# A change to a kernel

A Trainium2 kernel in Tile. Each change is traced through the code before it is run; then its result is given, and at the end why.

## The inputs

From the reference program:

~~~python
D_MODEL = 1024
BATCH = 1
SEQ = 1024
DEPTH = 1
DEC_BATCH = 1
DEC_SEQ = 32
PAST_LEN = 1024
CHUNK = 64
GLA_HEADS = 4
GLA_DK = 128
GLA_DV = 256
GLA_KEY = GLA_HEADS * GLA_DK
GLA_VAL = GLA_HEADS * GLA_DV
GLA_RANK = 16
GLA_TAU = 16.0
CONV_DIM = D_MODEL
CONV_W = 3
D_FF = -(-8 * D_MODEL // (3 * 256)) * 256
N_MOD = 6
EPS = 1e-6
IN_SIZES = (GLA_KEY, GLA_KEY, GLA_VAL, GLA_VAL, GLA_RANK, CONV_DIM, CONV_DIM, CONV_DIM, D_MODEL, D_MODEL)
IN_DIM = sum(IN_SIZES)
kernel_name = 'streaming_gla_shortconv_hybrid'
_drawn_inputs = setup_inputs
def setup_inputs(seed: int = 0) -> dict:
    key = jax.random.key(seed)
    ks = jax.random.split(key, 24)
    f32 = jnp.float32
    D = D_MODEL
    def nrm(k, shape, scale):
        return jax.random.normal(k, shape, f32) * scale
    return {
        'x_prompt': nrm(ks[0], (BATCH, SEQ, D), 1.0),
        'x_sample': nrm(ks[1], (DEC_BATCH, DEC_SEQ, D), 1.0),
        'c_prompt': nrm(ks[2], (BATCH, D), 1.0),
        'c_sample': nrm(ks[3], (DEC_BATCH, D), 1.0),
        'state_gla': nrm(ks[4], (DEPTH, DEC_BATCH, GLA_HEADS, GLA_DK, GLA_DV), 0.5),
        'cache_conv': nrm(ks[5], (DEPTH, DEC_BATCH, CONV_W - 1, CONV_DIM), 1.0),
        'w_mod': nrm(ks[6], (DEPTH, D, N_MOD * D), 0.5 * D ** -0.5),
        'b_mod': nrm(ks[7], (DEPTH, N_MOD * D), 0.02),
        'norm1_g': 1.0 + nrm(ks[8], (DEPTH, D), 0.02),
        'w_in': nrm(ks[9], (DEPTH, D, IN_DIM), D ** -0.5),
        'w_alpha': nrm(ks[10], (DEPTH, GLA_RANK, GLA_KEY), GLA_RANK ** -0.5),
        'b_alpha': nrm(ks[11], (DEPTH, GLA_KEY), 0.02),
        'gla_norm_g': 1.0 + nrm(ks[12], (DEPTH, GLA_DV), 0.02),
        'w_gla_out': nrm(ks[13], (DEPTH, GLA_VAL, D), GLA_VAL ** -0.5),
        'conv_w': nrm(ks[14], (DEPTH, CONV_W, CONV_DIM), CONV_W ** -0.5),
        'conv_b': nrm(ks[15], (DEPTH, CONV_DIM), 0.02),
        'w_conv_out': nrm(ks[16], (DEPTH, CONV_DIM, D), CONV_DIM ** -0.5),
        'w_o': nrm(ks[17], (DEPTH, D, D), D ** -0.5),
        'norm2_g': 1.0 + nrm(ks[18], (DEPTH, D), 0.02),
        'w_ffn_in': nrm(ks[19], (DEPTH, D, 2 * D_FF), D ** -0.5),
        'w_ffn_out': nrm(ks[20], (DEPTH, D_FF, D), D_FF ** -0.5),
        'norm_f_g': 1.0 + nrm(ks[21], (D,), 0.02),
    }
def setup_inputs(seed=0):
    import zlib
    import numpy as np
    out = dict(_drawn_inputs(seed))
    spreads = {}
    factors = {'b_alpha': 5.162, 'gla_norm_g': 8.0, 'conv_b': 8.0, 'norm2_g': 5.624, 'norm_f_g': 2.766}
    for name, (base, spread) in spreads.items():
        noise = np.random.default_rng([zlib.crc32(name.encode()), seed]).standard_normal(out[name].shape)
        drawn = base * np.exp(spread * noise) if base else spread * noise
        out[name] = __import__('jax').numpy.asarray(drawn.astype(out[name].dtype))
    for name, factor in factors.items():
        out[name] = (out[name] * factor).astype(out[name].dtype)
    return out
~~~

## The kernel

This version passes the check below. Parts that the changes do not touch are left out, as marked.

~~~python
from contextlib import ExitStack
import concourse.bass as bass
import concourse.tile as tile
from concourse import mybir
from concourse._compat import with_exitstack
F32 = mybir.dt.float32
F32R = mybir.dt.float32r
U8 = mybir.dt.uint8
AF = mybir.ActivationFunctionType
ALU = mybir.AluOpType
P = 128
D = 1024
KT = D // P
S = 1024
DS = 32
T = S + DS
NB = 3
BO = (0, 384, 768, T)
BW = 384
H = 4
DK = 128
DV = 256
RANK = 16
DFF = 2816
FT = DFF // P
EPS = 1e-6
QSCALE = DK ** -0.5
ITAU = 1.0 / 16.0
LEVELS = (64, 32, 16, 8, 4, 2, 1)
PARTS = (5, 5, 6, 6)
DVE_ADD = (5,)
KKB = 3
VSB = 1
EBB = 2
NRM = 5
DGL = 4
SSETS = 1
DTB = 1
ORDER2 = "p0 p1 p2 p3 p4 p5 p6 p7 s0 s1 w0 s2 s3 w1 s4 h0 h1 h2 s5 h3 s6 h4 s7 h5 h6 h7 c1".split()
W_LO = ('dve', 'pool')
W1_LO = ('pool', 'dve', 'pool', 'pool')
ORDER = "x0 w0 c0 m0 x1 c1 m1 x2 w1 x3 c2 m2 x4 w2 w3 g0 c4 c3 g1 x5 m3 m4 x6 x7 s0 s1 g2 g3 c5 m5 c7 c6 m6 g4 m7 g5 g6 g7".split()
Q0, K0, G0, CB0, CC0, CH0, GA0, GB0 = 0, 4, 8, 16, 24, 32, 40, 48
def blk(b):
    return slice(BO[b], BO[b + 1])
def wd(b):
    return BO[b + 1] - BO[b]
def segs(b):
    lo, hi = BO[b], BO[b + 1]
    if hi <= S:
        return [(lo, hi, 0)]
    return [(lo, S, 0), (S, hi, 1)]
# ... lines 53 to 81 left out
):
    nc = tc.nc
    const = ctx.enter_context(tc.tile_pool(name="const", bufs=1))
    wp = ctx.enter_context(tc.tile_pool(name="wp", bufs=2))
    r1 = ctx.enter_context(tc.tile_pool(name="r1", bufs=16))
    psm = ctx.enter_context(tc.tile_pool(name="psm", bufs=4, space=bass.MemoryType.PSUM))
    psx = ctx.enter_context(tc.tile_pool(name="psx", bufs=4, space=bass.MemoryType.PSUM))
    dram = ctx.enter_context(tc.tile_pool(name="dram", bufs=1, space=bass.MemoryType.DRAM))
    def f(t):
        return t.bitcast(F32)
    q_d = dram.tile([P, H, T], F32, name="q_d")
    k_d = dram.tile([P, H, T], F32, name="k_d")
    b_d = dram.tile([P, H, T], F32, name="b_d")
    v_d = dram.tile([T, H * DV], F32, name="v_d")
    o_d = dram.tile([P, 2 * H, T], F32, name="o_d")
    c_d = [dram.tile([P, T], F32, name=f"c_d{j}") for j in range(KT)]
    mg_d = [dram.tile([P, T], F32, name=f"mg_d{j}") for j in range(KT)]
    sb_d = [dram.tile([P, T], F32, name=f"sb_d{j}") for j in range(KT)]
    ident = const.tile([P, P], F32, name="ident")
    ones = const.tile([P, P], F32, name="ones")
    masks = const.tile([P, 2 * len(LEVELS) + 1, P], U8, name="masks")
    epst = const.tile([P, 1], F32, name="epst")
    bmod = const.tile([P, 48], F32, name="bmod")
    ngs = const.tile([P, 3, KT], F32, name="ngs")
    glag = const.tile([P, 2], F32, name="glag")
    convp = const.tile([P, 4, KT], F32, name="convp")
    balpha = const.tile([P, H], F32, name="balpha")
    mods = const.tile([P, 2, 48], F32, name="mods")
    cco = const.tile([P, 2, KT, 2], F32, name="cco")
    nc.vector.memset(ones, 1.0)
    nc.vector.memset(epst, EPS)
    def mm(ps, lhsT, rhs, start, stop):
        nc.tensor.matmul(ps, lhsT, rhs, start=start, stop=stop)
    def split(raw, hi, lo, hi_eng="act", lo_eng="pool"):
        if hi_eng == "act":
            nc.scalar.copy(hi, raw)
        else:
            nc.vector.tensor_copy(hi, raw)
        if lo_eng == "pool":
            nc.gpsimd.tensor_tensor(lo, raw, f(hi), op=ALU.subtract)
        else:
            nc.vector.tensor_tensor(lo, raw, f(hi), op=ALU.subtract)
    uid = [0]
    def nm(s):
        uid[0] += 1
        return f"{s}_{uid[0]}"
    pin = [False]
    def load(dst, src):
        ins = nc.sync.dma_start(dst, src)
        if pin[0]:
            tc.keep_in_program_order(ins)
    def load_w(ap, nk=KT, w=P, hi_eng="act", lo_eng="pool", raw=None, hl=None):
        if raw is None:
            raw = wp.tile([P, nk, w], F32, tag="raw", name=nm("raw"), bufs=2)
        if hl is None:
            hi = wp.tile([P, nk, w], F32R, tag="whi", name=nm("whi"), bufs=3)
            lo = wp.tile([P, nk, w], F32R, tag="wlo", name=nm("wlo"), bufs=3)
        else:
            hi, lo = hl
        load(raw, ap)
        split(raw, hi, lo, hi_eng, lo_eng)
        return hi, lo
    def gemm_block(ps, w, act, b, ks):
        hi, lo = w
        n = len(ks)
        for i, k in enumerate(ks):
            ah, al = act[k]
            mm(ps[:, : wd(b)], hi[:, k, :], ah[:, blk(b)], i == 0, False)
            mm(ps[:, : wd(b)], hi[:, k, :], al[:, blk(b)], False, False)
            mm(ps[:, : wd(b)], lo[:, k, :], ah[:, blk(b)], False, i == n - 1)
    def gemm(w, act, evac, nk=KT, blocks=range(NB)):
        for b in blocks:
            ps = psm.tile([P, 512], F32, tag="m", name=nm("ps"))
            gemm_block(ps, w, act, b, list(range(nk)))
            evac(b, ps[:, : wd(b)])
    with tc.tile_pool(name="p1", bufs=1) as p1:
        SL = "s"
        NSL = 9
        cb = p1.tile([P, 2, D], F32, name="cb")
        b1 = const.tile([P, KT], F32, name="b1")
        am1 = const.tile([P, 2, KT], F32, name="am1")
        am2 = const.tile([P, 2, KT], F32, name="am2")
# ... lines 164 to 166 left out
        warm = p1.tile([P, 1], F32, name="warm")
        nc.scalar.activation(warm, epst, AF.Sqrt)
        nc.vector.tensor_scalar(b1, bmod[:, 8:16], 1.0, None, op0=ALU.add)
        def cond(s):
            if s:
                load(cb[:, s, :], c_row[:, s * D : (s + 1) * D].to_broadcast([P, D]))
                return
            crow = p1.tile([1, D], F32, tag="wm", name=nm("crow"), bufs=5)
            load(crow, c_row[:, s * D : (s + 1) * D])
            for i in range(2):
                ps = psm.tile([P, 512], F32, tag="m", name=nm("pscb"))
                mm(ps, ones[0:1, :], crow[:, i * 512 : (i + 1) * 512], True, True)
                nc.vector.tensor_copy(cb[:, s, i * 512 : (i + 1) * 512], ps)
        pin[0] = True
        cond(0)
        def mod_tile(j, s=None):
            wm = p1.tile([P, D], F32, tag="wm", name=nm("wm"), bufs=5)
            load(wm, w_modT[j])
            for st in (0, 1) if s is None else (s,):
                junk = p1.tile([P, D], F32, tag="junk", name=nm("junk"), bufs=1)
                nc.vector.tensor_tensor_reduce(
                    junk, wm, cb[:, st, :], 1.0, 0.0, ALU.mult, ALU.add, mods[:, st, j : j + 1]
                )
        def scale_col(k, s):
            mod_tile(8 + k, s)
            nc.vector.tensor_scalar(
                am1[:, s, k : k + 1], mods[:, s, 8 + k : 9 + k], b1[:, k : k + 1], ngs[:, 0, k : k + 1],
                op0=ALU.add, op1=ALU.mult,
            )
        def shift_col(k, s):
            mod_tile(k, s)
            nc.vector.tensor_tensor(mods[:, s, k : k + 1], mods[:, s, k : k + 1], bmod[:, k : k + 1], op=ALU.add)
        HW = BO[2]
        xs, sqs, xm, ws = [], [], [], []
        ssq0 = p1.tile([P, T], F32, tag="sq", name="ssq0", bufs=4)
        def load_x(k):
            x = p1.tile([P, T], F32, tag=SL, name=f"x{k}", bufs=NSL)
            load(x, xT[k])
            xs.append(x)
            if k == 0:
                nc.scalar.activation(ssq0, x, AF.Square)
                sqs.append(ssq0)
                return
            sq = p1.tile([P, T], F32, tag="sq", name=nm("sq"), bufs=4)
            nc.scalar.activation(sq, x, AF.Square)
            (nc.vector if k in DVE_ADD else nc.gpsimd).tensor_tensor(ssq0, ssq0, sq, op=ALU.add)
        def scaled(k):
            hi, lo = (r1.tile([P, HW], F32R, tag="r1", name=nm("xm")) for _ in range(2))
            nc.scalar.activation(hi, xs[k][:, :HW], AF.Copy, scale=am1[:, 0, k : k + 1])
            nc.vector.scalar_tensor_tensor(
                lo, xs[k][:, :HW], am1[:, 0, k : k + 1], f(hi), op0=ALU.mult, op1=ALU.subtract
            )
            xm.append((hi, lo))
        def kmajor(pss, w3, act, k):
            ah, al = act
            for (i, b), t in pss.items():
                hi, lo = w3[i]
                ps = t[:, : wd(b)]
                mm(ps, hi[:, k, :], ah[:, blk(b)], k == 0, False)
                mm(ps, hi[:, k, :], al[:, blk(b)], False, False)
                mm(ps, lo[:, k, :], ah[:, blk(b)], False, k == KT - 1)
        def banks(keys):
            return {(i, b): ((psm, psx)[b]).tile([P, 512], F32, tag="mx"[b], name=nm("psk")) for i, b in keys}
        msc = p1.tile([P, 9], F32, name="msc")
        nc.gpsimd.memset(msc, 1.0)
        rstds = []
        def sums():
            psq = psx.tile([P, 512], F32, tag="x", name="psq")
            for c in range(9):
                n = min(P, T - c * P)
                for i, sq in enumerate(sqs):
                    mm(psq[:n, c : c + 1], sq[:, c * P : c * P + n], ones[:, 0:1], i == 0, i == len(sqs) - 1)
            nc.scalar.activation(msc[:, 0:8], psq[:, 0:8], AF.Sqrt, bias=epst, scale=1.0 / D)
            nc.scalar.activation(msc[:DS, 8:9], psq[:DS, 8:9], AF.Sqrt, bias=epst[:DS], scale=1.0 / D)
            nc.vector.reciprocal(msc, msc)
        def spread():
            rstd = p1.tile([P, T], F32, tag="sq", name="rstd", bufs=4)
            rstds.append(rstd)
            for c0, c1 in ((0, 4), (4, 8), (8, 9)):
                psb = psx.tile([P, 512], F32, tag="x", name=nm("psb"))
                n = min(P, T - c0 * P)
                for c in range(c0, c1):
                    mm(psb[:, (c - c0) * P : (c - c0) * P + n], msc[:, c : c + 1].to_broadcast([P, P]), ident[:, :n], True, True)
                w = (c1 - c0 - 1) * P + n
                nc.scalar.copy(rstd[:, c0 * P : c0 * P + w], psb[:, :w])
        pss = banks(((0, 0), (0, 1), (1, 0), (1, 1), (2, 0), (2, 1), (3, 0)))
        for item in ORDER:
# ... lines 254 to 260 left out
            elif kind == "w":
                hl = [p1.tile([P, KT, P], F32R, name=nm("hl")) for _ in range(2)] if k == 3 else None
# ... lines 263 to 269 left out
        xsm = p1.tile([P, KT, DS], F32, name="xsm")
        hs = p1.tile([P, KT, 2, DS], F32R, name="hs")
        def modulate_sample(k):
            xr, (hi, lo) = xsm[:, k, :], h[k]
            bias, scale = mods[:, 1, k : k + 1], am1[:, 1, k : k + 1]
            nc.scalar.activation(hi[:, S:T], xr, AF.Identity, bias=bias, scale=scale)
            nc.scalar.activation(xr, xr, AF.Identity, bias=bias, scale=scale)
            nc.vector.tensor_tensor(lo[:, S:T], xr, f(hi[:, S:T]), op=ALU.subtract)
            nc.gpsimd.tensor_copy(hs[:, k, 0, :], f(hi[:, S:T]))
            nc.gpsimd.tensor_copy(hs[:, k, 1, :], f(lo[:, S:T]))
        stk = []
        for i in range(4):
            tag, bufs = ("sq", 4) if i < 3 else (SL, NSL)
            stk.append(p1.tile([P, T], F32, tag=tag, name=nm("st"), bufs=bufs))
# ... lines 284 to 286 left out
        for item in ORDER2:
# ... lines 288 to 296 left out
            else:
                hi, lo = (r1.tile([P, T + 2], F32R, tag="r1", name=nm("h")) for _ in range(2))
# ... lines 299 to 311 left out
        def evac_to(dst_d, hd, scale):
            st = p1.tile([P, T], F32, tag=SL, name=nm("st"), bufs=NSL)
            def ev(b, ps):
                nc.scalar.activation(st[:, blk(b)], ps, AF.Copy, scale=scale)
                if b == NB - 1:
                    nc.scalar.dma_start(dst_d[:, hd, :], st)
            return ev
        pss = banks(((0, 1), (1, 0), (1, 1), (2, 0), (2, 1)))
# ... lines 320 to 328 left out
        war = p1.tile([P, KT, RANK], F32, tag="wm", name="war", bufs=5)
        wa = p1.tile([P, KT, 6, RANK], F32R, name="wa")
# ... lines 331 to 335 left out
        alr = p1.tile([6 * RANK, H * DK], F32, tag="wm", name="alr", bufs=5)
        al = p1.tile([6 * RANK, H * DK], F32R, name="al")
# ... lines 338 to 349 left out
        A = p1.tile([6 * RANK, T], F32R, tag="sq", name="A", bufs=4)
        for b in range(NB):
# ... lines 352 to 354 left out
            ps = psm.tile([P, 512], F32, tag="m", name=nm("psa"))
# ... lines 356 to 365 left out
        for m0, m1 in ((0, 8), (8, 15)):
            mf = p1.tile([P, 8, P], F32, tag="wm", name=nm("mf"), bufs=5)
            nc.scalar.dma_start(mf[:, : m1 - m0, :], masks_in[:, m0:m1, :])
            nc.vector.tensor_copy(masks[:, m0:m1, :], mf[:, : m1 - m0, :])
        cm = p1.tile([P, T], F32, tag=SL, name="cm", bufs=NSL)
        nc.vector.memset(cm, 1.0)
        nc.vector.memset(cm[:, 0 : S + 1 : P], 0.0)
        def decay(hd):
            ta = p1.tile([P, T], F32, tag=SL, name=nm("ta"), bufs=NSL)
            tb = p1.tile([P, T], F32, tag=SL, name=nm("tb"), bufs=NSL)
            for b in range(NB):
                ps = psx.tile([P, 512], F32, tag="x", name=nm("psl"))
# ... lines 378 to 386 left out
            td = p1.tile([P, T], F32, tag=SL, name=nm("td"), bufs=NSL)
# ... lines 388 to 395 left out
        def some_mods(n):
            for _ in range(n):
                if later:
                    mod_tile(later.pop(0))
        def head_tail(i):
            hi, lo = load_w(w_in[K0 + i])
            st = stk[i]
            ps = psm.tile([P, 512], F32, tag="m", name=nm("ps"))
# ... lines 404 to 409 left out
            bc = p1.tile([P, 1], F32, tag="bc", name=nm("bc"), bufs=2)
# ... lines 411 to 415 left out
        def group_tail(i):
            gemm(load_w(w_in[Q0 + i]), h, evq[i], blocks=(2,))
        tails = [(group_tail, i) for i in range(2)] + [(head_tail, i) for i in range(4)]
        for hd in range(H):
            decay(hd)
            vw = []
            for half in range(2):
                raw = wp.tile([P, 4, DV], F32, tag="raw", name=nm("vraw"), bufs=2)
                hi = wp.tile([P, 4, DV], F32R, tag="whi", name=nm("vhi"), bufs=3)
                lo = wp.tile([P, 4, DV], F32R, tag="wlo", name=nm("vlo"), bufs=3)
# ... lines 426 to 428 left out
            for tt in range(9):
                n = P if tt < 8 else DS
                sl = slice(tt * P, tt * P + n)
                ps = psm.tile([P, 512], F32, tag="m", name=nm("psv"))
# ... lines 433 to 445 left out
                vst = p1.tile([P, DV], F32, tag="vst", name=nm("vst"), bufs=3)
# ... lines 447 to 462 left out
    sh2 = [mods[:, s, 24:32] for s in range(2)]
    g1c = [mods[:, s, 16:24] for s in range(2)]
    g2c = [mods[:, s, 40:48] for s in range(2)]
    with tc.tile_pool(name="gl", bufs=1) as gl:
        ones_r = gl.tile([P, P], F32R, name="ones_r")
        nc.vector.tensor_copy(ones_r, ones)
        def mview(mask_index, heads):
            return masks[:, mask_index : mask_index + 1, :].to_broadcast([P, heads, P])
        s_sb = []
        for i in range(SSETS):
            pr = []
            for ab in range(2):
                t = gl.tile([P, H, P], F32, name=f"s_sb{i}{ab}")
# ... lines 476 to 478 left out
        def gt(shape, tag, bufs, dt=F32):
            return gl.tile(shape, dt, tag=tag, name=nm(tag), bufs=bufs)
        def transpose_k(kk):
            pst = psx.tile([P, 512], F32, tag="x", name=nm("pst"))
            for hd in range(H):
                nc.tensor.transpose(pst[:, hd * P : (hd + 1) * P], kk[:, hd, :], ident)
            hi, lo = (gt([P, H, P], "kk", KKB, F32R) for _ in range(2))
            hf, lf = (t.rearrange("p h n -> p (h n)") for t in (hi, lo))
            nc.scalar.copy(hf, pst)
            nc.vector.tensor_tensor(lf, pst, f(hf), op=ALU.subtract)
            return hi, lo
        def split_v(v):
            hi, lo = gt([P, H * DV], "vhi", VSB, F32R), gt([P, H * DV], "vlo", VSB, F32R)
            split(v, hi, lo, "act", "pool")
            return hi, lo
        def state_update(old, decay, kt, v):
            new = gt([P, H, DV], "state", 1) if old is None else old
            (kh, kl), (vh, vl) = kt, v
            for hp in range(2):
                psn = psx.tile([P, 512], F32, tag="x", name=nm("psn"))
# ... lines 499 to 514 left out
        def norm_sq(psos, n):
            sq = [gt([P, 512], "nrm", NRM) for _ in range(2)]
            for hf in range(2):
                nc.scalar.activation(sq[hf][:, :n], psos[hf][:, :n], AF.Square)
            ms = sq[0][:, :n]
            nc.vector.tensor_tensor(ms, ms, sq[1][:, :n], op=ALU.add)
            hi, lo = (gt([P, 512], "nrm", NRM, F32R) for _ in range(2))
            nc.scalar.copy(hi[:, :n], ms)
            nc.gpsimd.tensor_tensor(lo[:, :n], ms, f(hi[:, :n]), op=ALU.subtract)
            return sq + [hi, lo]
        def norm_out(sq, psos, n, dsts):
            ms = sq[0][:, :n]
            pms = psx.tile([P, 512], F32, tag="x", name=nm("pms"))
# ... lines 528 to 547 left out
        def sample():
# ... lines 549 to 570 left out
                def v3(ap):
                    return ap.rearrange("p (n s) -> p n s", s=2 * m)
# ... lines 573 to 594 left out
            for w in (work[:3], work[3:]):
                yield
                for kk, qq, mi in w:
                    ps = psx.tile([P, 512], F32, tag="x", name=nm("pss"))
# ... lines 599 to 602 left out
            for hf in range(2):
                pso = psx.tile([P, 512], F32, tag="x", name=nm("psos"))
# ... lines 605 to 609 left out
            pst = psx.tile([P, 512], F32, tag="x", name=nm("psts"))
# ... lines 611 to 617 left out
            for hp in range(2):
                psn = psx.tile([P, 512], F32, tag="x", name=nm("psns"))
# ... lines 620 to 627 left out
        def load_pair(pr):
# ... lines 629 to 632 left out
            BB = gt([P, 2, H, P], "bb", 1)
# ... lines 634 to 651 left out
            def v3(ap):
                return ap.rearrange("p h (n s) -> p (h n) s", s=2 * m)
            def v4(ap):
                return ap.rearrange("p a h (n s) -> p (a h n) s", s=2 * m)
# ... lines 656 to 685 left out
        def prep_diag(pair, ab):
            Z0, Z1, _, _ = pair
            kk, qq = (Z0[:, 0], Z1[:, 1]) if ab == 0 else (Z1[:, 0], Z0[:, 1])
            prod = gt([P, 512], "nrm", NRM)
            hi, lo = (gt([P, 512], "nrm", NRM, F32R) for _ in range(2))
            nc.gpsimd.tensor_tensor(prod.rearrange("p (h n) -> p h n", h=H), kk, qq, op=ALU.mult)
            split(prod, hi, lo, "act", "pool")
            return hi, lo
        def out_chunk(v, sc, qs, state):
            psos = []
            for hf in range(2):
                pso = psx.tile([P, 512], F32, tag="x", name=nm("pso"))
                for hd in range(H):
                    po = pso[:, hd * P : (hd + 1) * P]
                    c0 = hd * DV + hf * P
                    mm(po, v[:, c0 : c0 + P], sc[:, hd, :], True, state is None)
                    if state is not None:
                        mm(po, state[:, hd, hf * P : (hf + 1) * P], qs[:, hd, :], False, True)
                psos.append(pso)
            return psos, norm_sq(psos, 512)
        def finish_chunk(psos, sq, t0):
            oT = gt([P, 2 * H, P], "oT", 1)
            norm_out(sq, psos, 512, [oT[:, hf : 2 * H : 2, :] for hf in range(2)])
            nc.scalar.dma_start(o_d[:, :, t0 : t0 + P], oT)
        def prompt():
# ... lines 711 to 714 left out
            for pr in range(npair):
                Z0, Z1, BB, vs = pair
                SS = s_sb[pr % SSETS]
                for li in range(len(LEVELS)):
# ... lines 719 to 722 left out
                    ps = psx.tile([P, 512], F32, tag="x", name=nm("pslv"))
# ... lines 724 to 732 left out
                for ab in range(2):
                    ps = psx.tile([P, 512], F32, tag="x", name=nm("psdg"))
# ... lines 735 to 752 left out
        UE = T + 4
        def csegs(b):
            out = []
            for lo in range(BO[b], BO[b + 1], P):
                hi = min(lo + P, BO[b + 1])
                def nat(t, o, lo=lo, hi=hi):
                    if lo >= S:
                        return t[:, lo + 2 + o : hi + 2 + o]
                    v = t[:, lo + o : hi + o]
                    return v[:, ::-1] if (lo // P) % 2 else v
                out.append((lo, hi, nat))
            return out
        def conv():
            for j in range(KT):
# ... lines 767 to 769 left out
                def ev_cc(b, ps, ccs=ccs):
                    nc.scalar.copy(ccs[:, blk(b)], ps)
                def ev_ch(b, ps, ccs=ccs, u=u):
                    for lo, hi, nat in csegs(b):
                        nc.vector.tensor_tensor(nat(u, 2), ps[:, lo - BO[b] : hi - BO[b]], ccs[:, lo:hi], op=ALU.mult)
# ... lines 775 to 788 left out
                def ev_cb(b, ps, acc=acc, j=j, ccs=ccs):
                    for lo, hi, nat in csegs(b):
                        nc.vector.tensor_tensor(ccs[:, lo:hi], ps[:, lo - BO[b] : hi - BO[b]], nat(acc, 0), op=ALU.mult)
                    if b == NB - 1:
                        nc.scalar.dma_start(c_d[j], ccs[:, :T])
                yield from gemm_steps(load_w(w_in[CB0 + j]), h, ev_cb)
        def gemm_steps(w, act, evac):
            for b in range(NB):
                gemm(w, act, evac, blocks=(b,))
                yield
        def gla():
            yield from sample()
            yield from prompt()
        filler = conv()
        for _ in gla():
            next(filler, None)
        for _ in filler:
            pass
        nc.scalar.dma_start(cc_out, cco.rearrange("p s j r -> p (s j r)"))
    r2 = ctx.enter_context(tc.tile_pool(name="r2", bufs=1))
    def big(i):
        tag, bufs = ("a", 12) if i < 12 else ("x", 8)
        return r2.tile([P, T], F32R, tag=tag, name=nm("g"), bufs=bufs)
    def bt(b, tag, bufs=2):
        return r2.tile([P, BW], F32, tag=tag, name=nm(tag), bufs=bufs)[:, : wd(b)]
    og = []
    for j in range(KT):
        hi, lo = big(2 * j), big(2 * j + 1)
        og.append((hi, lo))
        def ev_g(b, ps, j=j, hi=hi, lo=lo):
            o = bt(b, "o")
            nc.sync.dma_start(o, o_d[:, j, blk(b)])
            sg = bt(b, "t")
            nc.scalar.activation(sg, ps, AF.Silu)
            nc.vector.tensor_tensor(sg, sg, o, op=ALU.mult)
            split(sg, hi[:, blk(b)], lo[:, blk(b)], "act", "dve")
        gemm(load_w(w_in[G0 + j]), h, ev_g)
    def gemm2(wa, acta, eva, wb, actb, evb, hook=None):
        for b in range(NB):
            if hook is not None and b == NB - 1:
                hook()
            psa = psm.tile([P, 512], F32, tag="m", name=nm("ps"))
            gemm_block(psa, wa, acta, b, list(range(KT)))
            t = eva(b, psa[:, : wd(b)])
            psb = psm.tile([P, 512], F32, tag="m", name=nm("ps"))
            gemm_block(psb, wb, actb, b, list(range(KT)))
            evb(b, psb[:, : wd(b)], t)
    for j in range(KT):
        def ev_ga(b, ps):
            sa = bt(b, "sa")
            nc.scalar.activation(sa, ps, AF.Sigmoid)
            return sa
        def ev_ya(b, ps, sa, j=j):
            nc.vector.tensor_tensor(sa, ps, sa, op=ALU.mult)
            nc.scalar.dma_start(mg_d[j][:, blk(b)], sa)
        gemm2(load_w(w_in[GA0 + j]), h, ev_ga, load_w(w_gla_out[j]), og, ev_ya)
    cpair = []
    for j in range(KT):
        def ev_gb(b, ps, j=j):
            sb = bt(b, "sa")
            nc.scalar.activation(sb, ps, AF.Sigmoid)
            nc.scalar.dma_start(sb_d[j][:, blk(b)], sb)
        gemm(load_w(w_in[GB0 + j]), h, ev_gb)
        hi, lo = big(2 * j), big(2 * j + 1)
        for b in range(NB):
            craw = bt(b, "sq", 3)
            nc.sync.dma_start(craw, c_d[j][:, blk(b)])
            split(craw, hi[:, blk(b)], lo[:, blk(b)], "act", "pool")
        cpair.append((hi, lo))
    mp = []
    for j in range(KT):
        hi = r1.tile([P, T], F32R, tag="r1", name=nm("mhi"))
        lo = r1.tile([P, T], F32R, tag="r1", name=nm("mlo"))
        def ev_yb(b, ps, j=j, hi=hi, lo=lo):
            sb, mg = bt(b, "sm", 4), bt(b, "sm", 4)
            nc.sync.dma_start(sb, sb_d[j][:, blk(b)])
            nc.sync.dma_start(mg, mg_d[j][:, blk(b)])
            nc.vector.tensor_tensor(sb, ps, sb, op=ALU.mult)
            nc.vector.tensor_tensor(sb, sb, mg, op=ALU.add)
            split(sb, hi[:, blk(b)], lo[:, blk(b)], "act", "dve")
        gemm(load_w(w_conv_out[j]), cpair, ev_yb)
        mp.append((hi, lo))
    def add_gated(dst, src, ps, gate, j, b):
        for lo, hi, s in segs(b):
            nc.vector.scalar_tensor_tensor(
                dst[:, lo:hi], ps[:, lo - BO[b] : hi - BO[b]], gate[s][:, j : j + 1], src[:, lo - src_off(src, b) : hi - src_off(src, b)],
                op0=ALU.mult, op1=ALU.add,
            )
    def src_off(src, b):
        return BO[b] if src.shape[-1] < T else 0
    ssq, ssq_last = [None] * NB, []
    def sq_acc(x, b, first, apart=False):
        q2 = bt(b, "t")
        nc.scalar.activation(q2, x[:, blk(b)], AF.Square)
        if apart:
            ssq_last.append(q2)
        elif first:
            ssq[b] = bt(b, "sq", 3)
            nc.vector.tensor_copy(ssq[b], q2)
        else:
            nc.vector.tensor_tensor(ssq[b], ssq[b], q2, op=ALU.add)
    def inv_rms(b):
        ps = psx.tile([P, 512], F32, tag="x", name=nm("pss"))
        parts = [ssq[b]] + ssq_last
        for i, part in enumerate(parts):
            mm(ps[:, : wd(b)], ones, part, i == 0, i == len(parts) - 1)
        r = bt(b, "sq", 3)
        nc.scalar.activation(r, ps[:, : wd(b)], AF.Sqrt, bias=epst, scale=1.0 / D)
        nc.vector.reciprocal(r, r)
        return r
    h2 = []
    for k in range(KT):
        if k < 6:
            h2.append((big(0), big(0)))
        else:
            h2.append(tuple(r1.tile([P, T], F32R, tag="r1", name=nm("hh")) for _ in range(2)))
    rs2 = {}
    def norm2(b, ks):
        if b not in rs2:
            rs2[b] = inv_rms(b)
        r = rs2[b]
        for k in ks:
            hi, lo = h2[k]
            xr = bt(b, "o")
            for a0, a1, s in segs(b):
                sl = slice(a0 - BO[b], a1 - BO[b])
                sh = sh2[s][:, k : k + 1]
                nc.vector.scalar_tensor_tensor(
                    xr[:, sl], x1[k][:, a0:a1], am2[:, s, k : k + 1], r[:, sl], op0=ALU.mult, op1=ALU.mult
                )
                nc.scalar.activation(hi[:, a0:a1], xr[:, sl], AF.Identity, bias=sh)
                nc.vector.scalar_tensor_tensor(
                    lo[:, a0:a1], xr[:, sl], sh, f(hi[:, a0:a1]), op0=ALU.add, op1=ALU.subtract
                )
    x1 = [r2.tile([P, T], F32, tag="x", name=nm("x1"), bufs=8) for _ in range(KT)]
    for pb in range(NB):
        for j in range(KT):
            def ev_o(b, ps, j=j):
                xb = bt(b, "xb")
                nc.sync.dma_start(xb, xT[j][:, blk(b)])
                add_gated(x1[j], xb, ps, g1c, j, b)
                sq_acc(x1[j], b, j == 0)
            gemm(load_w(w_o[j]), mp, ev_o, blocks=(pb,))
        if pb < NB - 1:
            norm2(pb, range(6))
    rs2[NB - 1] = inv_rms(NB - 1)
    for b in range(NB - 1):
        norm2(b, (6, 7))
    def finish(b, last):
        r = inv_rms(b)
        for g in ((0, 1), (2, 3), (4, 5), (6, 7)):
            n = wd(b)
            yt = r1.tile([P, T], F32, tag="r1", name=nm("yt"))[:, : 2 * n]
            for i, j in enumerate(g):
                xv = x1[j][:, blk(b)]
                yv = yt[:, i * n : (i + 1) * n]
                if last:
                    eng = nc.gpsimd if j in (3, 5, 7) else nc.vector
                    eng.tensor_tensor(yv, xv, r, op=ALU.mult)
                else:
                    nc.vector.scalar_tensor_tensor(yv, xv, ngs[:, 2, j : j + 1], r, op0=ALU.mult, op1=ALU.mult)
            (nc.sync if last else nc.scalar).dma_start(
                y_out[g[0] : g[-1] + 1, :, blk(b)].rearrange("j p n -> p j n"),
                yt.rearrange("p (j n) -> p j n", n=n),
            )
    f0 = 0
    for part, nf in enumerate(PARTS):
        final = part == len(PARTS) - 1
        ap = []
        for i in range(nf):
            fi = f0 + i
            hi, lo = (r1.tile([P, T], F32R, tag="r1", name=nm("a")) for _ in range(2))
            def ev_gt(b, ps):
                sg = bt(b, "sa")
                nc.scalar.activation(sg, ps, AF.Silu)
                return sg
            def ev_up(b, ps, sg, hi=hi, lo=lo):
                nc.vector.tensor_tensor(sg, ps, sg, op=ALU.mult)
                split(sg, hi[:, blk(b)], lo[:, blk(b)], "act", "pool")
            gemm2(load_w(w_ffn_in[fi]), h2, ev_gt, load_w(w_ffn_in[FT + fi]), h2, ev_up,
                  hook=(lambda: norm2(NB - 1, range(KT))) if fi == 0 else None)
            ap.append((hi, lo))
        held = {}
        def w_last(j):
            if j not in held:
                hl = None
                if final and j >= 3:
                    hl = [r2.tile([P, nf, P], F32R, tag="a", name=nm("wl"), bufs=12) for _ in range(2)]
                held[j] = load_w(w_ffn_out[j, :, f0 : f0 + nf, :], nk=nf, hl=hl)
            return held[j]
        for bs in ((0,), (1,), (2,)) if final else (range(NB),):
            for j in range(KT):
                def ev_f(b, ps, j=j):
                    add_gated(x1[j], x1[j], ps, g2c, j, b)
                    if final:
                        sq_acc(x1[j], b, j == 0, b == NB - 1 and j == KT - 1)
                        if b == NB - 1:
                            xv = x1[j][:, blk(b)]
                            nc.scalar.activation(xv, xv, AF.Copy, scale=ngs[:, 2, j : j + 1])
# ... lines 988 to 992 left out
def kernel(**inputs):
# ... lines 994 to 997 left out
    def c(a):
        return np.ascontiguousarray(a)
    def pack(w):
        k, n = w.shape
        return c(w.reshape(k // P, P, n // P, P).transpose(2, 1, 0, 3))
    def cols(v):
        return c(v.reshape(-1, P).T)
# ... lines 1005 to 1015 left out
        same = (pos[:, None] // (2 * m)) == (pos[None, :] // (2 * m))
# ... lines 1017 to 1020 left out
    arrays = {
# ... lines 1022 to 1029 left out
        "w_alpha": c(np.tile(g["w_alpha"][0], (6, 1))),
# ... lines 1031 to 1047 left out
    args = [
        nc.dram_tensor("in_" + n, t.shape, mybir.dt.from_np(t.dtype), kind="ExternalInput").ap()
        for n, t in arrays.items()
    ]
    args += [nc.dram_tensor("out_" + n, s, F32, kind="ExternalOutput").ap() for n, s in outs.items()]
# ... lines 1053 to 1066 left out
~~~

## The check

Each version is built for the chip and then run in the instruction-level simulator with its race detector on. The run must end, and the outputs must be finite and agree with the reference within bounds. A version can fail by a data race, a semaphore race, a deadlock, NaN or inf, wrong values, a read of memory that it has not written, or a refusal by the build. The simulator fills memory that was never written with NaN and refuses most reads of bytes that still belong to an earlier tile. Tile gives a tile its slot at its first write; tiles of one tag take their slots in the order in which the code first writes them, while other ready work may be reordered; a deadlock over slots is found when the kernel is built. The race detector takes semaphore waits and drains, with what follows from them, as order. Queue order serves between TensorE's matmuls and transposes, except in the row-tile case below; on another engine it does not order a compute instruction's write after an earlier compute instruction's read, whatever the distance. It also counts as data races, when nothing orders them, two engines on one PSUM bank and 32-partition quadrant, reads included; two matmuls from different row tiles of one tiling mode into one bank and quadrant; and two Pool instructions in which different Q7 cores both read or both write the same 16 partitions, the cores being counted from each operand's start partition. A wait on an engine's compute instruction covers its earlier compute instructions. Most reads of SBUF or PSUM bytes last written under another tensor's name are refused, padding included.

## Change 1, to the kernel above

~~~diff
--- before.py
+++ after.py
@@ -27,7 +27,9 @@
 QSCALE = DK ** -0.5
 ITAU = 1.0 / 16.0
 LEVELS = (64, 32, 16, 8, 4, 2, 1)
-PARTS = (5, 5, 6, 6)
+PARTS = (4, 6, 6, 6)
+CW = 264
+NCH = T // CW
 DVE_ADD = (5,)
 KKB = 3
 VSB = 1
@@ -45,11 +47,8 @@
     return slice(BO[b], BO[b + 1])
 def wd(b):
     return BO[b + 1] - BO[b]
-def segs(b):
-    lo, hi = BO[b], BO[b + 1]
-    if hi <= S:
-        return [(lo, hi, 0)]
-    return [(lo, S, 0), (S, hi, 1)]
+def ck(c):
+    return slice(c * CW, (c + 1) * CW)
 @with_exitstack
 def hybrid_trunk(
     ctx: ExitStack,
@@ -809,133 +808,250 @@
     def big(i):
         tag, bufs = ("a", 12) if i < 12 else ("x", 8)
         return r2.tile([P, T], F32R, tag=tag, name=nm("g"), bufs=bufs)
-    def bt(b, tag, bufs=2):
-        return r2.tile([P, BW], F32, tag=tag, name=nm(tag), bufs=bufs)[:, : wd(b)]
-    og = []
+    cpair = []
+    with tc.tile_pool(name="t3", bufs=1) as t3:
+        def bt(b, tag, bufs=2):
+            return t3.tile([P, BW], F32, tag=tag, name=nm(tag), bufs=bufs)[:, : wd(b)]
+        og = []
+        for j in range(KT):
+            hi, lo = big(2 * j), big(2 * j + 1)
+            og.append((hi, lo))
+            def ev_g(b, ps, j=j, hi=hi, lo=lo):
+                o = bt(b, "o")
+                nc.sync.dma_start(o, o_d[:, j, blk(b)])
+                sg = bt(b, "t")
+                nc.scalar.activation(sg, ps, AF.Silu)
+                nc.vector.tensor_tensor(sg, sg, o, op=ALU.mult)
+                split(sg, hi[:, blk(b)], lo[:, blk(b)], "act", "dve")
+            gemm(load_w(w_in[G0 + j]), h, ev_g)
+        for j in range(KT):
+            wa, wb = load_w(w_in[GA0 + j]), load_w(w_gla_out[j])
+            for b in range(NB):
+                psa = psm.tile([P, 512], F32, tag="m", name=nm("ps"))
+                gemm_block(psa, wa, h, b, list(range(KT)))
+                sa = bt(b, "sa")
+                nc.scalar.activation(sa, psa[:, : wd(b)], AF.Sigmoid)
+                psb = psm.tile([P, 512], F32, tag="m", name=nm("ps"))
+                gemm_block(psb, wb, og, b, list(range(KT)))
+                nc.vector.tensor_tensor(sa, psb[:, : wd(b)], sa, op=ALU.mult)
+                nc.scalar.dma_start(mg_d[j][:, blk(b)], sa)
+        for j in range(KT):
+            def ev_gb(b, ps, j=j):
+                sb = bt(b, "sa")
+                nc.scalar.activation(sb, ps, AF.Sigmoid)
+                nc.scalar.dma_start(sb_d[j][:, blk(b)], sb)
+            gemm(load_w(w_in[GB0 + j]), h, ev_gb)
+            hi, lo = big(2 * j), big(2 * j + 1)
+            for b in range(NB):
+                craw = bt(b, "sq", 3)
+                nc.sync.dma_start(craw, c_d[j][:, blk(b)])
+                split(craw, hi[:, blk(b)], lo[:, blk(b)], "act", "pool")
+            cpair.append((hi, lo))
+    t4 = ctx.enter_context(tc.tile_pool(name="t4", bufs=1, reuse_waits="tile"))
+    def td(dt=F32):
+        return t4.tile([P, 2 * CW], dt, tag="d", name=nm("d"), bufs=7)
+    def te(dt=F32):
+        return t4.tile([P, CW], dt, tag="e", name=nm("e"), bufs=8)
+    def gemm_cols(ps, w, act, ks):
+        hi, lo = w
+        n = len(ks)
+        for i, k in enumerate(ks):
+            ah, al = act(k)
+            mm(ps, hi[:, k, :], ah, i == 0, False)
+            mm(ps, hi[:, k, :], al, False, False)
+            mm(ps, lo[:, k, :], ah, False, i == n - 1)
+    def psc():
+        return psm.tile([P, 512], F32, tag="m", name=nm("ps"))[:, :CW]
+    mp = [
+        [tuple(r1.tile([P, 4, CW], F32R, tag="r1", name=nm("mp")) for _ in range(2)) for _ in range(2)]
+        for _ in range(NCH)
+    ]
     for j in range(KT):
-        hi, lo = big(2 * j), big(2 * j + 1)
-        og.append((hi, lo))
-        def ev_g(b, ps, j=j, hi=hi, lo=lo):
-            o = bt(b, "o")
-            nc.sync.dma_start(o, o_d[:, j, blk(b)])
-            sg = bt(b, "t")
-            nc.scalar.activation(sg, ps, AF.Silu)
-            nc.vector.tensor_tensor(sg, sg, o, op=ALU.mult)
-            split(sg, hi[:, blk(b)], lo[:, blk(b)], "act", "dve")
-        gemm(load_w(w_in[G0 + j]), h, ev_g)
-    def gemm2(wa, acta, eva, wb, actb, evb, hook=None):
-        for b in range(NB):
-            if hook is not None and b == NB - 1:
-                hook()
-            psa = psm.tile([P, 512], F32, tag="m", name=nm("ps"))
-            gemm_block(psa, wa, acta, b, list(range(KT)))
-            t = eva(b, psa[:, : wd(b)])
-            psb = psm.tile([P, 512], F32, tag="m", name=nm("ps"))
-            gemm_block(psb, wb, actb, b, list(range(KT)))
-            evb(b, psb[:, : wd(b)], t)
-    for j in range(KT):
-        def ev_ga(b, ps):
-            sa = bt(b, "sa")
-            nc.scalar.activation(sa, ps, AF.Sigmoid)
-            return sa
-        def ev_ya(b, ps, sa, j=j):
-            nc.vector.tensor_tensor(sa, ps, sa, op=ALU.mult)
-            nc.scalar.dma_start(mg_d[j][:, blk(b)], sa)
-        gemm2(load_w(w_in[GA0 + j]), h, ev_ga, load_w(w_gla_out[j]), og, ev_ya)
-    cpair = []
-    for j in range(KT):
-        def ev_gb(b, ps, j=j):
-            sb = bt(b, "sa")
-            nc.scalar.activation(sb, ps, AF.Sigmoid)
-            nc.scalar.dma_start(sb_d[j][:, blk(b)], sb)
-        gemm(load_w(w_in[GB0 + j]), h, ev_gb)
-        hi, lo = big(2 * j), big(2 * j + 1)
-        for b in range(NB):
-            craw = bt(b, "sq", 3)
-            nc.sync.dma_start(craw, c_d[j][:, blk(b)])
-            split(craw, hi[:, blk(b)], lo[:, blk(b)], "act", "pool")
-        cpair.append((hi, lo))
-    mp = []
-    for j in range(KT):
-        hi = r1.tile([P, T], F32R, tag="r1", name=nm("mhi"))
-        lo = r1.tile([P, T], F32R, tag="r1", name=nm("mlo"))
-        def ev_yb(b, ps, j=j, hi=hi, lo=lo):
-            sb, mg = bt(b, "sm", 4), bt(b, "sm", 4)
-            nc.sync.dma_start(sb, sb_d[j][:, blk(b)])
-            nc.sync.dma_start(mg, mg_d[j][:, blk(b)])
+        w = load_w(w_conv_out[j])
+        for c in range(NCH):
+            sb, mg = te(), te()
+            nc.sync.dma_start(sb, sb_d[j][:, ck(c)])
+            nc.sync.dma_start(mg, mg_d[j][:, ck(c)])
+            ps = psc()
+            gemm_cols(ps, w, lambda k: (cpair[k][0][:, ck(c)], cpair[k][1][:, ck(c)]), range(KT))
             nc.vector.tensor_tensor(sb, ps, sb, op=ALU.mult)
             nc.vector.tensor_tensor(sb, sb, mg, op=ALU.add)
-            split(sb, hi[:, blk(b)], lo[:, blk(b)], "act", "dve")
-        gemm(load_w(w_conv_out[j]), cpair, ev_yb)
-        mp.append((hi, lo))
-    def add_gated(dst, src, ps, gate, j, b):
-        for lo, hi, s in segs(b):
+            hi, lo = mp[c][j // 4]
+            split(sb, hi[:, j % 4, :], lo[:, j % 4, :], "act", "dve")
+    x1 = [r2.tile([P, T], F32, tag="x", name=nm("x1"), bufs=8) for _ in range(KT)]
+    ssq, rs = [None] * NCH, [None] * NCH
+    ops = [[None] * 7 for _ in range(2)]
+    def segments(c0, c1):
+        return [(lo, hi, s) for lo, hi, s in ((c0, min(c1, S), 0), (max(c0, S), c1, 1)) if lo < hi]
+    def out_proj(j, w, c):
+        xb = te()
+        nc.sync.dma_start(xb, xT[j][:, ck(c)])
+        ps = psc()
+        gemm_cols(ps, w, lambda k: tuple(t[:, k % 4, :] for t in mp[c][k // 4]), range(KT))
+        for lo, hi, s in segments(c * CW, (c + 1) * CW):
+            sl = slice(lo - c * CW, hi - c * CW)
             nc.vector.scalar_tensor_tensor(
-                dst[:, lo:hi], ps[:, lo - BO[b] : hi - BO[b]], gate[s][:, j : j + 1], src[:, lo - src_off(src, b) : hi - src_off(src, b)],
-                op0=ALU.mult, op1=ALU.add,
+                x1[j][:, lo:hi], ps[:, sl], g1c[s][:, j : j + 1], xb[:, sl], op0=ALU.mult, op1=ALU.add
             )
-    def src_off(src, b):
-        return BO[b] if src.shape[-1] < T else 0
-    ssq, ssq_last = [None] * NB, []
-    def sq_acc(x, b, first, apart=False):
-        q2 = bt(b, "t")
-        nc.scalar.activation(q2, x[:, blk(b)], AF.Square)
+        if j == 0:
+            ssq[c] = te()
+            nc.scalar.activation(ssq[c], x1[j][:, ck(c)], AF.Square)
+        else:
+            q2 = te()
+            nc.scalar.activation(q2, x1[j][:, ck(c)], AF.Square)
+            nc.vector.tensor_tensor(ssq[c], ssq[c], q2, op=ALU.add)
+    def inv_rms(ssqs, n):
+        ps = psx.tile([P, 512], F32, tag="x", name=nm("pss"))
+        for i, part in enumerate(ssqs):
+            mm(ps[:, :n], ones, part, i == 0, i == len(ssqs) - 1)
+        r = td()[:, :n] if n > CW else te()
+        nc.scalar.activation(r, ps[:, :n], AF.Sqrt, bias=epst, scale=1.0 / D)
+        nc.vector.reciprocal(r, r)
+        return r
+    def make_ops(q):
+        for i in range(7):
+            ops[q][i] = []
+            for _ in range(2):
+                if q == 0 and len(ops[q][i]) + 2 * i < 12:
+                    ops[q][i].append(r2.tile([P, 4, CW], F32R, tag="a", name=nm("op"), bufs=12))
+                else:
+                    ops[q][i].append(r1.tile([P, 4, CW], F32R, tag="r1", name=nm("op")))
+    B11, B21, B22, T4, T1, T2, T3 = range(7)
+    def put(q, i, k, src):
+        hi, lo = ops[q][i]
+        nc.scalar.copy(hi[:, k, :], src)
+        nc.vector.tensor_tensor(lo[:, k, :], src, f(hi[:, k, :]), op=ALU.subtract)
+    def prep_ops(q):
+        for k in range(4):
+            hb = [td(), td()]
+            v = [[hb[r][:, e * CW : (e + 1) * CW] for e in range(2)] for r in range(2)]
+            for e in range(2):
+                c = 2 * q + e
+                for r in range(2):
+                    kk = k + 4 * r
+                    nc.gpsimd.tensor_tensor(v[r][e], x1[kk][:, ck(c)], rs[c], op=ALU.mult)
+                    for lo, hi, s in segments(c * CW, (c + 1) * CW):
+                        sl = v[r][e][:, lo - c * CW : hi - c * CW]
+                        nc.vector.tensor_scalar(
+                            sl, sl, am2[:, s, kk : kk + 1], sh2[s][:, kk : kk + 1], op0=ALU.mult, op1=ALU.add
+                        )
+            (b11, b12), (b21, b22) = v
+            put(q, B11, k, b11)
+            put(q, B21, k, b21)
+            ta, tb = td(), td()
+            t1, t2, t3_, t4_ = ta[:, :CW], ta[:, CW:], tb[:, :CW], tb[:, CW:]
+            nc.vector.tensor_tensor(t1, b12, b11, op=ALU.subtract)
+            put(q, T1, k, t1)
+            nc.vector.tensor_tensor(t2, b22, t1, op=ALU.subtract)
+            put(q, T2, k, t2)
+            nc.vector.tensor_tensor(t3_, b22, b12, op=ALU.subtract)
+            put(q, T3, k, t3_)
+            put(q, B22, k, b22)
+            nc.vector.tensor_tensor(t4_, b21, t2, op=ALU.subtract)
+            put(q, T4, k, t4_)
+    for pas in ((0, 1), (2,), (3,)):
+        for j in range(KT):
+            w = load_w(w_o[j], lo_eng="pool" if j % 2 else "dve")
+            for c in pas:
+                out_proj(j, w, c)
+        for c in pas:
+            rs[c] = inv_rms([ssq[c]], CW)
+        if pas == (0, 1):
+            make_ops(0)
+            prep_ops(0)
+    make_ops(1)
+    prep_ops(1)
+    a_d = [dram.tile([P, T], F32, name=f"a_d{i}") for i in range(FT)]
+    gran = [0]
+    def granule(src, lo_eng):
+        gran[0] += 1
+        tag = ("whi", "wlo")[gran[0] % 2]
+        t = wp.tile([P, KT, P], F32R, tag=tag, name=nm("wg"), bufs=3)
+        hi, lo = t[:, :4, :], t[:, 4:, :]
+        nc.scalar.copy(hi, src)
+        lo_eng.tensor_tensor(lo, src, f(hi), op=ALU.subtract)
+        return hi, lo
+    def wsum(x, y, op):
+        t = td()[:, : 4 * P].rearrange("p (k n) -> p k n", k=4)
+        nc.vector.tensor_tensor(t, x, y, op=op)
+        return t
+    def product(ps, w, b, first):
+        (wh, wl), (bh, bl) = w, b
+        for k in range(4):
+            for i, (l, r) in enumerate(((wh, bh), (wh, bl), (wl, bh))):
+                nc.tensor.matmul(
+                    ps, l[:, k, :], r[:, k, :], start=first and k == 0 and i == 0,
+                    stop=k == 3 and i == 2, skip_group_check=True,
+                )
+    def ffn_pair(fi):
+        gt_ = wp.tile([P, KT, P], F32, tag="raw", name=nm("raw"), bufs=2)
+        up_ = wp.tile([P, KT, P], F32, tag="raw", name=nm("raw"), bufs=2)
+        load(gt_, w_ffn_in[fi])
+        load(up_, w_ffn_in[FT + fi])
+        x11, x12, x21, x22 = gt_[:, :4, :], gt_[:, 4:, :], up_[:, :4, :], up_[:, 4:, :]
+        X = [psm.tile([P, 512], F32, tag="m", name=nm("psX"))[:, :CW] for _ in range(2)]
+        V = [psx.tile([P, 512], F32, tag="x", name=nm("psV"))[:, :CW] for _ in range(2)]
+        W = [psx.tile([P, 512], F32, tag="x", name=nm("psW"))[:, :CW] for _ in range(2)]
+        def products(dst, w, i, first):
+            for q in range(2):
+                product(dst[q], w, ops[q][i], first)
+        def copies(src):
+            out = []
+            for q in range(2):
+                t = te()
+                nc.scalar.copy(t, src[q])
+                out.append(t)
+            return out
+        products(X, granule(x11, nc.vector), B11, True)
+        p1 = copies(X)
+        products(W, granule(x12, nc.gpsimd), B21, True)
+        s1 = wsum(x21, x22, ALU.add)
+        s2 = wsum(s1, x11, ALU.subtract)
+        products(X, granule(s2, nc.vector), T2, False)
+        u2 = copies(X)
+        for q in range(2):
+            nc.vector.tensor_tensor(p1[q], W[q], p1[q], op=ALU.add)
+            nc.scalar.activation(p1[q], p1[q], AF.Silu)
+        s3 = wsum(x11, x21, ALU.subtract)
+        products(V, granule(s3, nc.vector), T3, True)
+        products(X, granule(s1, nc.vector), T1, False)
+        u4 = copies(X)
+        for q in range(2):
+            nc.vector.tensor_tensor(u4[q], V[q], u4[q], op=ALU.add)
+        s4 = wsum(x12, s2, ALU.subtract)
+        products(X, granule(s4, nc.vector), B22, False)
+        products(V, granule(x22, nc.gpsimd), T4, False)
+        for q in range(2):
+            g2 = te()
+            nc.scalar.activation(g2, X[q], AF.Silu)
+            a = td()
+            nc.vector.tensor_tensor(a[:, CW:], u4[q], g2, op=ALU.mult)
+            nc.vector.tensor_tensor(u2[q], V[q], u2[q], op=ALU.add)
+            nc.vector.tensor_tensor(a[:, :CW], u2[q], p1[q], op=ALU.mult)
+            nc.scalar.dma_start(a_d[fi][:, 2 * q * CW : 2 * (q + 1) * CW], a)
+    for fi in range(FT):
+        ffn_pair(fi)
+    def unit(i, dt=F32R):
+        if i % 7 < 4:
+            return r1.tile([P, T], dt, tag="r1", name=nm("a"))
+        return r2.tile([P, T], dt, tag="a", name=nm("a"), bufs=12)
+    nu = [0]
+    def next_unit(dt=F32R):
+        nu[0] += 1
+        return unit(nu[0], dt)
+    ssq_last = []
+    ssb = [None] * NB
+    def sq_acc(j, b, apart):
+        q2 = td()[:, : wd(b)]
+        nc.scalar.activation(q2, x1[j][:, blk(b)], AF.Square)
         if apart:
             ssq_last.append(q2)
-        elif first:
-            ssq[b] = bt(b, "sq", 3)
-            nc.vector.tensor_copy(ssq[b], q2)
+        elif j == 0:
+            ssb[b] = q2
         else:
-            nc.vector.tensor_tensor(ssq[b], ssq[b], q2, op=ALU.add)
-    def inv_rms(b):
-        ps = psx.tile([P, 512], F32, tag="x", name=nm("pss"))
-        parts = [ssq[b]] + ssq_last
-        for i, part in enumerate(parts):
-            mm(ps[:, : wd(b)], ones, part, i == 0, i == len(parts) - 1)
-        r = bt(b, "sq", 3)
-        nc.scalar.activation(r, ps[:, : wd(b)], AF.Sqrt, bias=epst, scale=1.0 / D)
-        nc.vector.reciprocal(r, r)
-        return r
-    h2 = []
-    for k in range(KT):
-        if k < 6:
-            h2.append((big(0), big(0)))
-        else:
-            h2.append(tuple(r1.tile([P, T], F32R, tag="r1", name=nm("hh")) for _ in range(2)))
-    rs2 = {}
-    def norm2(b, ks):
-        if b not in rs2:
-            rs2[b] = inv_rms(b)
-        r = rs2[b]
-        for k in ks:
-            hi, lo = h2[k]
-            xr = bt(b, "o")
-            for a0, a1, s in segs(b):
-                sl = slice(a0 - BO[b], a1 - BO[b])
-                sh = sh2[s][:, k : k + 1]
-                nc.vector.scalar_tensor_tensor(
-                    xr[:, sl], x1[k][:, a0:a1], am2[:, s, k : k + 1], r[:, sl], op0=ALU.mult, op1=ALU.mult
-                )
-                nc.scalar.activation(hi[:, a0:a1], xr[:, sl], AF.Identity, bias=sh)
-                nc.vector.scalar_tensor_tensor(
-                    lo[:, a0:a1], xr[:, sl], sh, f(hi[:, a0:a1]), op0=ALU.add, op1=ALU.subtract
-                )
-    x1 = [r2.tile([P, T], F32, tag="x", name=nm("x1"), bufs=8) for _ in range(KT)]
-    for pb in range(NB):
-        for j in range(KT):
-            def ev_o(b, ps, j=j):
-                xb = bt(b, "xb")
-                nc.sync.dma_start(xb, xT[j][:, blk(b)])
-                add_gated(x1[j], xb, ps, g1c, j, b)
-                sq_acc(x1[j], b, j == 0)
-            gemm(load_w(w_o[j]), mp, ev_o, blocks=(pb,))
-        if pb < NB - 1:
-            norm2(pb, range(6))
-    rs2[NB - 1] = inv_rms(NB - 1)
-    for b in range(NB - 1):
-        norm2(b, (6, 7))
+            nc.vector.tensor_tensor(ssb[b], ssb[b], q2, op=ALU.add)
     def finish(b, last):
-        r = inv_rms(b)
+        r = inv_rms([ssb[b]] + ssq_last, wd(b))
         for g in ((0, 1), (2, 3), (4, 5), (6, 7)):
             n = wd(b)
             yt = r1.tile([P, T], F32, tag="r1", name=nm("yt"))[:, : 2 * n]
@@ -956,17 +1072,10 @@
         final = part == len(PARTS) - 1
         ap = []
         for i in range(nf):
-            fi = f0 + i
-            hi, lo = (r1.tile([P, T], F32R, tag="r1", name=nm("a")) for _ in range(2))
-            def ev_gt(b, ps):
-                sg = bt(b, "sa")
-                nc.scalar.activation(sg, ps, AF.Silu)
-                return sg
-            def ev_up(b, ps, sg, hi=hi, lo=lo):
-                nc.vector.tensor_tensor(sg, ps, sg, op=ALU.mult)
-                split(sg, hi[:, blk(b)], lo[:, blk(b)], "act", "pool")
-            gemm2(load_w(w_ffn_in[fi]), h2, ev_gt, load_w(w_ffn_in[FT + fi]), h2, ev_up,
-                  hook=(lambda: norm2(NB - 1, range(KT))) if fi == 0 else None)
+            raw = next_unit(F32)
+            nc.sync.dma_start(raw, a_d[f0 + i])
+            hi, lo = next_unit(), next_unit()
+            split(raw, hi, lo, "act", "dve" if i % 2 else "pool")
             ap.append((hi, lo))
         held = {}
         def w_last(j):
@@ -979,9 +1088,13 @@
         for bs in ((0,), (1,), (2,)) if final else (range(NB),):
             for j in range(KT):
                 def ev_f(b, ps, j=j):
-                    add_gated(x1[j], x1[j], ps, g2c, j, b)
+                    for lo, hi, s in segments(BO[b], BO[b + 1]):
+                        xv = x1[j][:, lo:hi]
+                        nc.vector.scalar_tensor_tensor(
+                            xv, ps[:, lo - BO[b] : hi - BO[b]], g2c[s][:, j : j + 1], xv, op0=ALU.mult, op1=ALU.add
+                        )
                     if final:
-                        sq_acc(x1[j], b, j == 0, b == NB - 1 and j == KT - 1)
+                        sq_acc(j, b, b == NB - 1 and j == KT - 1)
                         if b == NB - 1:
                             xv = x1[j][:, blk(b)]
                             nc.scalar.activation(xv, xv, AF.Copy, scale=ngs[:, 2, j : j + 1])
~~~

### Trace

**Step 1. Hunks in order.**
- Constants: PARTS becomes (4, 6, 6, 6), CW = 264, NCH = 1056 / 264 = 4.
- `segs` goes and `ck` arrives.
- The `bt` tiles move into a scoped pool `t3` (tags o, t, sa, sq). `gemm2` is inlined.
- New pool `t4`: tag "d" with 7 slots of 2112 B, tag "e" with 8 slots of 1056 B.
- `mp` becomes 16 r1 tiles [P, 4, CW]. conv_out and out_proj run per 264-column chunk.
- `make_ops`/`prep_ops` make 28 operand tiles (12 in "a", 16 in r1).
- `ffn_pair`: seven block products in banks X (psm) and V, W (psx), with results to DRAM `a_d`.
- `unit`/`next_unit`: the FFN-out activations come from r1 or "a" by `i % 7`.
- `sq_acc`, `finish` and `ev_f` are adapted to the new helpers.

**Step 2. PARTS.** 4+6+6+6 = 22 = FT. `w_ffn_out[j, :, f0 : f0 + nf, :]` with nf up to 6 fits the [P, KT, P] raw slot (768 of 1024 columns).

**Step 3. SBUF space.** The old `bt` tags held 15 × 1536 = 23040 B. `t4` holds 7·2112 + 8·1056 = 23232 B, and `t3` (9 × 1536) is closed before it opens. Sum with 32-byte padding: const 4128; wp 8 × 4096 = 32768; r1 16 × 4256 = 68096; r2 20 × 4224 = 84480; t4 23232. The total is 212704 against about 212,800, which leaves about 100 B. It fits on the printed tiles; a const tile in an unseen line could narrow that. The keyword `reuse_waits="tile"` is builder behaviour that no printed line explains.

**Step 4. Is the seven-product algebra right?** X takes P1 = x11·b11, then S2·T2 (gives U2), then S1·T1 (U4), then S4·b22. With S4 = x12 − S2, X ends as gate, second column block. `p1 = W + p1` is x11·b11 + x12·b21: gate, first block. V is S3·T3, and `u4 = V + U4` is up, second block. `t4_ = b21 - t2` is the negated Winograd T4, so V + x22·t4_ + U2 is up, first block. The stores match: `a[:, :CW]` takes u2·silu(p1) and `a[:, CW:]` takes u4·silu(X). The values are right.

**Step 5. PSUM groups.** X, V and W are six tiles, each alone in its bank. `start=first and k == 0 and i == 0` fires once per bank, so later products accumulate on bits that are still set. The Trainium skill's PSUM page allows a synchronised read of a partial sum in mid group, which is what `copies(X)` does, and Tile serialises same-bank pairs of engines. Each VectorE instruction here has at most one PSUM input: `W[q], p1[q]`; `V[q], u4[q]`. GpSimd only sees SBUF (`x1`, `rs`, granules). Legal.

**Step 6. Do tags "e" and "d" run short?** In `ffn_pair`, p1, u2 and u4 take six "e" slots and two g2 make eight, which equals 8. In out_proj the live ones are among rs0, rs1, rs2, ssq, xb and q2, under 8. For "d", prep_ops has hb×2, ta, tb = 4 per k; ffn_pair has s1 to s4 and a. Both are under 7. Unwritten bytes: td as [:, :512] is written and read over the same range, and `a` is written in both halves before the DMA. Closed.

**Step 7. r1 across mp and ops.** mp fills all 16. After pass (0, 1), mp[0] and mp[1] are dead (8 slots), and ops[0] needs 2 r1 for T3 (index 6: 0 + 12 is not < 12). After pass (3,) all mp tiles are dead, and ops[1] needs 14: 14 + 2 = 16. Exactly full, not over. The 12 "a" slots are those of cpair, dead after conv_out.

**Step 8. x tag.** og and cpair each put 4 tiles in "x" (8 in all). x1[0..3] take og's slots, and x1[4..7] take cpair's, which are freed after conv_out. Fine.

**Step 9. wp granules.** Seven per pair alternate whi and wlo, each dead after two products; 3 slots each suffice. raw holds gt_ and up_, 2 of 2.

**Step 10. Units in the FFN-out parts.** `next_unit` increments first. Part 0 uses 3·4 = 12 numbers (1–12), part 1 13–30, part 2 31–48, part 3 49–66. Numbers with i % 7 in {4, 5, 6} go to "a". First trip: raw 1, hi 2, lo 3 are all r1. Middle, part 1: at most 12 live ap tiles over 28 slots, and w_last there uses whi/wlo, so nothing blocks.

Last part, i = 0..5:
- raw 49, hi 50, lo 51: residues 0, 1, 2, r1.
- raw 52 r1; hi 53, lo 54: residues 4, 5, both "a".
- raw 55 "a" (transient); hi 56, lo 57 r1.
- raw 58 and hi 59 r1; lo 60 residue 4, "a".
- raw 61 "a" (transient); hi 62 residue 6, "a"; lo 63 r1.
- raw 64, hi 65, lo 66: 1, 2, 3, r1.

So four of the twelve ap tiles (53, 54, 60, 62) sit in "a".

**Step 11. Who else takes "a" in that part?** `if final and j >= 3: hl = [r2.tile([P, nf, P], F32R, tag="a", ... bufs=12) for _ in range(2)]`. For j = 3..7 this is 10 tiles. `held` is made once per part, outside `for bs in ((0,), (1,), (2,))`, so each pair serves all three column blocks. Live at once: 4 + 10 = 14, against 12 slots. Before the change ap lay wholly in r1 (12 of 16), and after the last read of `h2` "a" carried only the 10.

**Step 12. Can something be freed in time?** In block pass (0,): after units 53, 54, 60 and 62, j = 3 takes slots 5–6, j = 4 7–8, j = 5 9–10, j = 6 11–12. j = 7 finds none. A slot comes back only when a wl pair or an ap tile has its last reader. For both, that reader is a gemm of pass (2,). Could those matmuls run ahead? Their `ps` tiles come from tag "m" with 4 slots, first written in code order. Pass (0,) j = 7 must write its bank before pass (1,) j = 0 writes one, and its matmuls need the j = 7 weights. The circle is closed: j = 7's split waits for pass (2,), and pass (2,) waits for j = 7. The gemm call itself is in unprinted lines 988–992, but the three-pass loop, the memo in `held` and 3 slots of whi/wlo for j = 0..2 fix its form.

**Step 13. Remaining places.** `finish` gets r from td since 384 and 288 exceed 264. `ssq_last` is added to only at b = 2, j = 7. Each `a_d[i]` is fully written in two halves before its read. The unseen conv, prompt and sample bodies are untouched by the diff.

**Step 14. Weighing.** The new arithmetic and banks hold. The margin of about 100 B and the unexplained pool keyword are smaller doubts of a refusal. The certain fault on every schedule is the demand for 14 live tiles on the 12 slots of tag "a" in the last part, which the build should meet as a slot deadlock. The forecast is a deadlock.

Verdict before the run: it deadlocks (chance of passing: 5 in 100).

### Result

The version deadlocked.

~~~text
DeadlockException: Deadlock detected!
Tile wl_2520_18933 (needed by I-18937, InstTensorCopy from kernel.py::116) is waiting for a slot of tag 'a' of pool 'r2' (bufs=12); all of that tag's slots are held by a_2471_18703, a_2472_18704, a_2478_18716, a_2480_18721, wl_2500_18817, wl_2501_18818, wl_2505_18846, wl_2506_18847, wl_2510_18875, wl_2511_18876, wl_2515_18904, wl_2516_18905.
If the tiles on a line above must be live at the same time, raise bufs= for their tag or give some of them another tag.
  line 1166, in kernel: with tile.TileContext(nc, schedule_with_timeline_sim=True) as tc:
~~~

## Trying a fix

Steps 10 to 12 found this. The holders `a_2471`, `a_2472`, `a_2478`, `a_2480` are units 53, 54, 60, 62; the eight held `wl` tiles serve j = 3 to 6, and `wl_2520` starts j = 7. With all five `hl` pairs kept in tag `a`, the repair must leave ten `a` slots; `unit` can use `r1`, keeping `bufs=12`.

~~~diff
--- before.py
+++ after.py
@@ -1033,5 +1033,5 @@
         ffn_pair(fi)
     def unit(i, dt=F32R):
-        if i % 7 < 4:
+        if final or i % 7 < 4:
             return r1.tile([P, T], dt, tag="r1", name=nm("a"))
         return r2.tile([P, T], dt, tag="a", name=nm("a"), bufs=12)
~~~

In the last part tag `a` then serves only ten `wl` tiles, under its 12 slots. Tag `r1` carries twelve lasting activations, leaving four of 16 slots for passing raw tiles and later the `yt` tiles. `final` is set before `unit` is called, and no space is added. The four places for a part's rotation elsewhere stay. Remaining risk lies in what the deadlock hid: the pool keyword and the rounding of the seven-product form. Chance of passing: 77 in 100.

The patched version passed the check.

The pass confirms that keeping the last part's activations out of tag `a` lets the build finish and the values agree; the patched version was not run on a chip. The patch cures the fault and adds no explicit wait. It gives up the last part's spread over two tags, so its raw tiles share `r1` too. Another place is the tag of j = 7's `hl` pair in `w_last`; no run tested that.

## Why change 1 failed

The rule is that tiles which must be live together cannot outnumber the slots of their tag. It comes from the code's `bufs=12` and the message: every holder is read again in the pass over block 2, which cannot begin before the first pass has used the waiting weights. Before the change the last part's activations lay in `r1`, so `held` had enough slots of `a` for its pairs.

On a chip. The build stops while the instructions are being ordered, so no program exists and nothing reaches a chip.

The trace in hindsight. Steps 10 to 12 decided it, and they hold. The sum in step 3 comes again to 212704 B, about 100 B short of the limit. The patched version keeps the same `t4` sizes and `reuse_waits="tile"`, and it passed, so neither of that step's doubts led to a refusal. Step 12 inferred the form of the `gemm` call in left-out lines; the message names the holders that this form predicts, though it does not show the call.

To carry over. When a change spreads tiles over tags by a running counter, work out the counter's values for each part and add the tiles of that tag that everything else keeps live at the same time, then compare the sum with its `bufs`.
